# A change to a kernel

A Trainium2 kernel in raw Bass. Each change is traced through the code before it is run; then its result is given, and at the end why.

## The inputs

From the reference program:

~~~python
D_MODEL = 1024
BATCH = 1
SEQ = 512
DEPTH = 1
SGU_WIDTH = D_MODEL
SGU_GROUPS = 8
SGU_GROUP_DIM = SGU_WIDTH // SGU_GROUPS
CHUNK = 128
HEAD_DIM = 64
N_Q_HEADS = D_MODEL // HEAD_DIM
N_KV_HEADS = N_Q_HEADS // 4
Q_PER_KV = N_Q_HEADS // N_KV_HEADS
WINDOW = 128
BLOCK = 128
ROPE_DIM = HEAD_DIM // 4
ROPE_THETA = 500000.0
ATTN_WIDTH = N_Q_HEADS * HEAD_DIM
KV_WIDTH = N_KV_HEADS * HEAD_DIM
D_FF = 4 * D_MODEL
EPS = 1e-6
IN_SPLITS = (SGU_WIDTH, SGU_WIDTH, ATTN_WIDTH, KV_WIDTH, KV_WIDTH, D_MODEL, D_MODEL)
IN_WIDTH = sum(IN_SPLITS)
kernel_name = "hybrid_gated_sgu_swa_sink_block"
_drawn_inputs = setup_inputs
def setup_inputs(seed: int = 0) -> dict:
    key = jax.random.key(seed)
    ks = jax.random.split(key, 20)
    f32 = jnp.float32
    def nrm(k, shape, scale):
        return jax.random.normal(k, shape, dtype=f32) * scale
    def gain(k, shape):
        return 1.0 + 0.05 * jax.random.normal(k, shape, dtype=f32)
    x = jax.random.normal(ks[0], (BATCH, SEQ, D_MODEL), dtype=f32)
    offset = jax.random.randint(ks[1], (BATCH, 1), 0, 4096, dtype=jnp.int32)
    positions = offset + jnp.arange(SEQ, dtype=jnp.int32)[None, :]
    return {
        "x": x,
        "positions": positions,
        "w_in": nrm(ks[2], (DEPTH, D_MODEL, IN_WIDTH), D_MODEL ** -0.5),
        "ln_v_gain": gain(ks[3], (DEPTH, SGU_WIDTH)),
        "ln_v_bias": nrm(ks[4], (DEPTH, SGU_WIDTH), 0.02),
        "w_spatial": nrm(ks[5], (DEPTH, SGU_GROUPS, CHUNK, CHUNK), CHUNK ** -0.5),
        "b_spatial": gain(ks[6], (DEPTH, SGU_GROUPS, CHUNK)),
        "sinks": nrm(ks[7], (DEPTH, N_Q_HEADS), 0.5),
        "w_a": nrm(ks[8], (DEPTH, SGU_WIDTH, D_MODEL), SGU_WIDTH ** -0.5),
        "w_b": nrm(ks[9], (DEPTH, ATTN_WIDTH, D_MODEL), ATTN_WIDTH ** -0.5),
        "w_o": nrm(ks[10], (DEPTH, D_MODEL, D_MODEL), D_MODEL ** -0.5),
        "norm_mix_pre": gain(ks[11], (DEPTH, D_MODEL)),
        "norm_mix_post": gain(ks[12], (DEPTH, D_MODEL)),
        "w_ff_in": nrm(ks[13], (DEPTH, D_MODEL, D_FF), D_MODEL ** -0.5),
        "w_ff_out": nrm(ks[14], (DEPTH, D_FF, D_MODEL), D_FF ** -0.5),
        "norm_ff_pre": gain(ks[15], (DEPTH, D_MODEL)),
        "norm_ff_post": gain(ks[16], (DEPTH, D_MODEL)),
    }
def setup_inputs(seed=0):
    import zlib
    import numpy as np
    out = dict(_drawn_inputs(seed))
    spreads = {}
    factors = {'ln_v_gain': 2.96, 'ln_v_bias': 7.304, 'sinks': 8.0}
    for name, (base, spread) in spreads.items():
        noise = np.random.default_rng([zlib.crc32(name.encode()), seed]).standard_normal(out[name].shape)
        drawn = base * np.exp(spread * noise) if base else spread * noise
        out[name] = __import__('jax').numpy.asarray(drawn.astype(out[name].dtype))
    for name, factor in factors.items():
        out[name] = (out[name] * factor).astype(out[name].dtype)
    return out
~~~

## The kernel

This version passes the check below. Parts that the changes do not touch are left out, as marked.

~~~python
from contextlib import ExitStack
import numpy as np
import concourse.bass as bass
from concourse import mybir
F32 = mybir.dt.float32
F32R = mybir.dt.float32r
I32 = mybir.dt.int32
ACT = mybir.ActivationFunctionType
ALU = mybir.AluOpType
P = 128
D = 1024
S = 512
TT = S // P
KT = D // P
HD = 64
NQ = D // HD
NKV = NQ // 4
QPK = NQ // NKV
NH = NQ + 2 * NKV
ROT = HD // 4 // 2
GROUPS = 8
FF = 4 * D
IN_W = 3 * D + 2 * NKV * HD + 2 * D
EPS = 1e-6
SCRATCH = 2048
ROOT_MEAN = D ** -0.5
NEG = -1e30
WARM_UP = 40
SLOTS = 4
UNIT = KT * P
COL = 512
C_U, C_V, C_Q = 0, D, 2 * D
C_KV = C_Q + D
C_GATES = C_KV + 2 * NKV * HD
U_QKV = 0
U_SIDE = U_QKV + 12
SIDE = 3 * KT
U_VSGU = U_SIDE + SIDE
U_WB = U_VSGU + 8
U_WA = U_WB + 8
U_WO = U_WA + 8
U_FF = U_WO + 8
CHUNKS = 4
FF_UNITS = FF // P // CHUNKS
PAIRS = FF_UNITS // 2
PRODUCTS = ["P1", "P5", "P6", "P7", "P4", "P3", "P2"]
ITEMS = FF_UNITS + 2 * len(PRODUCTS)
UNITS = U_FF + CHUNKS * ITEMS
LAST_TWO = [(CHUNKS - 1, "P3"), (CHUNKS - 1, "P2")]
LEFT = {"P1": 0, "P2": 1, "P4": 2, "P5": 3, "P6": 4, "P7": 5, "P3": 6}
ROTATING = ["P1", "P6", "P4", "P2"]
SUMS = ["T1a", "T1b", "T3a", "T2a", "T2b", "T3b", "T4a", "T4b"]
def item(c, n):
    return c * ITEMS + n
def product_item(c, name, h):
    return item(c, FF_UNITS + 2 * PRODUCTS.index(name) + h)
def up_slot(m):
    n = m % FF_UNITS
    return n if n < SLOTS else n % 2
def up_loads(m):
    return U_FF // SLOTS + sum(up_slot(x) == up_slot(m) for x in range(m + 1))
def ff_unit(m):
    return item(m // FF_UNITS, m % FF_UNITS)
def _pe_counts():
    unit_done, bank_done, n = {}, {}, 0
    def columns(first, units):
        nonlocal n
        for u in range(first, first + units):
            n += 1
            unit_done[u] = bank_done[u, 0] = n
    def rows(first, units, inside=SLOTS):
        nonlocal n
        last = first + units - 1
        for u in range(first, min(first + inside, last)):
            n += 1
            unit_done[u] = n
        if inside < units:
            for t in range(TT - 1):
                n += 1
                bank_done[last, t] = n
            for u in range(first + inside, last + 1):
                n += 1
                unit_done[u] = n
            bank_done[last, TT - 1] = n
        else:
            for t in range(TT):
                n += 1
                bank_done[last, t] = n
            unit_done[last] = n
    for b in range(3):
        rows(U_QKV + b * SLOTS, SLOTS)
    columns(U_SIDE, SIDE)
    for b in range(2):
        rows(U_VSGU + b * SLOTS, SLOTS)
    columns(U_WB, KT)
    columns(U_WA, KT)
    rows(U_WO, SLOTS)
    rows(U_WO + SLOTS, SLOTS, inside=0)
    for c in range(CHUNKS):
# ... lines 100 to 115 left out
UNIT_DONE, BANK_DONE = _pe_counts()
BLOCK_COUNTS = SLOTS - 1 + TT
A_SIDE = 2 * TT
A_VSGU = A_SIDE + SIDE
A_WO = A_VSGU + 2 * TT
A_FF = A_WO + TT
V_KV = 0
V_WB = V_KV + TT
V_WA = V_WB + KT
V_WO = V_WA + KT
V_FF = V_WO + TT
Q_MIX = TT - 1
T_QK = TT
T_FF = T_QK + KT + NKV
SIDE_AHEAD = 4
STEPS = TT * NKV
SLOT_COUNT = STEPS + 2
WO_ORDER = {
# ... lines 134 to 140 left out
def _before(kind, other):
    order = WO_ORDER["act"]
    return [sum(k == other for k, _ in order[:order.index((kind, t))]) for t in range(TT)]
SQX_BEFORE, SQ_BEFORE = _before("sq", "sqx"), _before("sqx", "sq")
K_STEPS = [7] * NKV + [9] * NKV + [10] * (STEPS - 2 * NKV) + [10, 6]
def k_steps_until(slot):
    return sum(K_STEPS[:slot + 1])
def side_finished(slot):
    before = k_steps_until(slot - 1) // KT if slot else 0
    return range(SIDE_AHEAD + before, SIDE_AHEAD + k_steps_until(slot) // KT)
def mix_groups_after(unit):
    return {3: [0, 1], 4: [2, 3], 5: [4, 5], 6: [6, 7]}.get(unit, [])
def _two_pi_parts():
    rest, parts = 2 * np.pi, []
    for low in (-9, -21, -33):
        part = np.floor(rest * 2.0 ** -low) * 2.0 ** low
        parts.append(float(part))
        rest -= part
    return parts + [float(np.float32(rest))]
TWO_PI = _two_pi_parts()
ROUND = 1.5 * 2.0 ** 23
PI32 = 3.1415925
INV_FREQ = [float(np.float32(500000.0 ** (-2 * i / (2 * ROT)))) for i in range(ROT)]
def hybrid_block(nc, x, positions, w_in, ln_v_gain, ln_v_bias, w_spatial, b_spatial, sinks, w_a, w_b,
# ... lines 165 to 168 left out
    def rows(w):
        return w[0].rearrange("(k p) n -> p k n", p=P)
    w_in_v, w_a_v, w_b_v, w_o_v = rows(w_in), rows(w_a), rows(w_b), rows(w_o)
    w_ff_in_v, w_ff_out_v = rows(w_ff_in), rows(w_ff_out)
    with ExitStack() as ctx:
        def sem(name):
            return ctx.enter_context(nc.semaphore(name))
        def keep(name, shape, dt=F32):
            return ctx.enter_context(nc.sbuf_tensor(name, shape, dt))
# ... lines 178 to 181 left out
        def group(stack, spec):
            return [stack.enter_context(nc.sbuf_tensor(n, s, d)) for n, s, d in spec]
# ... lines 184 to 188 left out
        ctx.enter_context(nc.sbuf_tensor("region_a", [P, PAIRS * 11 * 2 * P], F32))
# ... lines 190 to 203 left out
        neg_sink = keep("neg_sink", [P, NQ])
        ssq = keep("ssq", [P, 6, TT])
        ssq_eps = keep("ssq_eps", [P, 2, TT])
        var_eps = keep("var_eps", [P, 5, TT])
        rstd = keep("rstd", [P, 5, TT])
        neg_half = keep("neg_half", [P, 1])
        ln_stats = keep("ln_stats", [P, TT, 2, 6])
        ln_mv = keep("ln_mv", [P, TT, 2])
# ... lines 212 to 248 left out
        ctx.enter_context(nc.sbuf_tensor("region_b", [P, 23552], F32))
        acc = ctx.enter_context(nc.psum_tensor("acc", [P, 4, COL], F32))
        aux = ctx.enter_context(nc.psum_tensor("aux", [P, 4, COL], F32))
# ... lines 252 to 265 left out
        w_mix_made = sem("w_mix_made")
        ssq_dve, ssq_act = sem("ssq_dve"), sem("ssq_act")
        ssq_x1 = sem("ssq_x1")
        half_scaled = sem("half_scaled")
# ... lines 270 to 286 left out
        down_loaded = [sem(f"down_loaded{j}") for j in range(PAIRS)]
        relu_made, sq_made, s_made, t_made = sem("relu_made"), sem("sq_made"), sem("s_made"), sem("t_made")
        op_hi_made, op_lo_made = sem("op_hi_made"), sem("op_lo_made")
        taken, merge_step = sem("taken"), sem("merge_step")
        ff_ready, ff_squared, gained, y_made = sem("ff_ready"), sem("ff_squared"), sem("gained"), sem("y_made")
        scaled, x1_stored, added = sem("scaled"), sem("x1_stored"), sem("added")
        dve_step, act_step, pool_step = sem("dve_step"), sem("act_step"), sem("pool_step")
        q_pair = (actA_hi, actA_lo)
        t_raw = w_raw[:, 2:4].rearrange("p a (j n) -> p (a j) n", n=COL)
        def right_raw(name, h):
            pairs = slice(2 * h, 2 * h + 2)
            if name in ("P5", "P6", "P4"):
                return t_raw[:, pairs]
            row, col = {"P1": (0, 0), "P7": (0, 1), "P2": (1, 0), "P3": (1, 1)}[name]
            return down_raw[:, pairs, row, col * COL:(col + 1) * COL]
        block = ctx.enter_context(nc.Block())
        def stationary(ring, j):
            return ring[:, j].rearrange("p (k n) -> p k n", k=KT)
        def moving(ring, j):
            return ring[:, j].rearrange("p (k n) -> p k n", n=COL)
        @block.sync
        def _(sp):
            def slot_free(u):
                sp.wait_ge(lo_made, u - SLOTS + 1)
            def load_columns(j, w, col):
                sp.dma_start(stationary(w_raw, j), w[:, 0:KT, col]).then_inc(w_loaded[j], 16)
            def load_rows(j, w, k, col):
                sp.dma_start(moving(w_raw, j), w[:, k:k + 2, col]).then_inc(w_loaded[j], 16)
            def load_x(t):
                sp.dma_start(x0[:, t], x_v[:, t]).then_inc(x_in[t], 16)
# ... lines 317 to 362 left out
            def load_up(m):
                c, n = divmod(m, FF_UNITS)
                if n >= SLOTS:
                    sp.wait_ge(lo_made, U_FF + ff_unit(m - 4 if n < 6 else m - 2) + 1)
                elif c == 0:
                    slot_free(U_FF + m)
                elif n < 2:
                    sp.wait_ge(lo_made, U_FF + ff_unit(c * FF_UNITS - 2 + n) + 1)
                else:
                    sp.wait_ge(lo_made, U_FF + product_item(c - 1, "P4", n - 2) + 1)
                load_columns(up_slot(m), w_ff_in_v, slice(m * P, (m + 1) * P))
            def load_down(c, j):
                if c:
                    sp.wait_ge(lo_made, U_FF + item(c, 0))
                elif j >= 2:
                    sp.wait_ge(turned, T_FF + TT)
                k = c * FF_UNITS + 2 * j
                sp.dma_start(down_raw[:, j], w_ff_out_v[:, k:k + 2, :]).then_inc(down_loaded[j], 16)
# ... lines 381 to 403 left out
        def _(pool):
            steps = [0]
            def after(ins):
                steps[0] += 1
                ins.then_inc(pool_step, 1)
                pool.wait_ge(pool_step, steps[0])
            after(nc.gpsimd.memset(neg_half[:], -0.5))
            after(nc.gpsimd.memset(ident[:], 0.0))
            nc.gpsimd.affine_select(out=ident[:], in_=ident[:], compare_op=ALU.not_equal, fill=1.0, base=0,
                                    pattern=[[-1, P]], channel_multiplier=1).then_inc(pool_consts, 1)
            def power(norm, t, signal):
                nc.gpsimd.tensor_tensor(rstd[:, norm, t:t + 1], var_eps[:, norm, t:t + 1], neg_half[:],
                                        ALU.pow).then_inc(signal, 1)
            def inv_sqrt(mean, norm, t, signal):
                after(nc.gpsimd.tensor_scalar(var_eps[:, norm, t:t + 1], mean, EPS, None, ALU.add))
                power(norm, t, signal)
            for t in range(TT):
                pool.wait_ge(ssq_act if t else ssq_dve, max(t, 1))
                inv_sqrt(ssq[:, 0, t:t + 1], 0, t, rstd_made)
            for i in range(ROT):
                last = nc.gpsimd.memset(inv_freq[:, i:i + 1], INV_FREQ[i])
# ... lines 425 to 430 left out
            def part(pT, block):
                pattern, sign, op = ([[0, QPK], [-1, P]], 1, ALU.is_gt) if block == 0 else (
                    [[0, QPK], [1, P]], -1, ALU.is_ge)
                return nc.gpsimd.affine_select(out=pT[:, block].rearrange("p (h q) -> p h q", q=P),
                                               in_=pT[:, 1].rearrange("p (h q) -> p h q", q=P), compare_op=op,
                                               fill=0.0, base=0, pattern=pattern, channel_multiplier=sign)
# ... lines 437 to 450 left out
            def halves(part, norm, t, signal):
                after(nc.gpsimd.tensor_tensor(var_eps[:, norm, t:t + 1], ssq_eps[:, part // 4, t:t + 1],
                                              ssq[:, part + 1, t:t + 1], ALU.add))
                power(norm, t, signal)
            def first_half(part, counted):
                pool.wait_ge(ssq_act, counted)
                after(nc.gpsimd.tensor_scalar(ssq_eps[:, part // 4], ssq[:, part], EPS, None, ALU.add))
            first_half(1, Q_MIX + TT)
            for kind, t in WO_ORDER["pool"]:
# ... lines 460 to 462 left out
                else:
                    pool.wait_ge(ssq_x1, t + 1)
                    inv_sqrt(ssq[:, 3, t:t + 1], 3, t, rstd_x1)
            def ff_rstd(t, squared):
                pool.wait_ge(ff_squared, squared)
                after(nc.gpsimd.tensor_tensor(var_eps[:, 4, t:t + 1], ssq_eps[:, 1, t:t + 1],
                                              ssq[:, 4, t:t + 1], ALU.add))
                power(4, t, rstd_ff)
            def ff_half(tiles, squared):
                pool.wait_ge(ff_squared, squared)
                after(nc.gpsimd.tensor_scalar(ssq_eps[:, 1, tiles], ssq[:, 5, tiles], EPS, None, ALU.add))
            def add_out(n, src, t, half):
                pool.wait_ge(scaled, n + 1)
                nc.gpsimd.dma_start(out_v[:, t, half * COL:(half + 1) * COL], src,
                                    accum_op=ALU.add).then_inc(added, 16)
            ff_half(slice(2, 4), 2)
            ff_rstd(2, 3)
# ... lines 480 to 491 left out
        def _(act):
            def round_unit(j, loads, used):
                act.wait_ge(w_loaded[j], loads)
                if used is not None:
                    act.wait_ge(pe_done, used)
                nc.scalar.activation(w_hi[:, j], w_raw[:, j], ACT.Copy).then_inc(hi_made, 1)
            def hi_of(u):
                round_unit(u % SLOTS, 16 * (u // SLOTS + 1), UNIT_DONE[u - SLOTS] if u >= SLOTS else None)
            def hi_after(i, u, per=SLOTS):
                counts = UNIT_DONE[u + per] - UNIT_DONE[u]
                round_unit(u % SLOTS, i * (16 * per // SLOTS) + 16 * (u // SLOTS + 2), i * counts + UNIT_DONE[u])
            act.dma_start(pos_i[:], pos_v, allow_slow_non_contiguous=True).then_inc(consts_in, 16)
            act.dma_start(sink_b[:], sinks[0:1, :].to_broadcast([P, NQ])).then_inc(consts_in, 16)
            def turned_tile(t):
                p = 2 * (t % 2)
                return aux[:, p:p + 2].rearrange("p a (k s) -> p (a k) s", s=P)
            def turn_hi(base, t, hi):
                act.wait_ge(turned, base + t + 1)
                nc.scalar.activation(hi[:, :, t * P:(t + 1) * P], turned_tile(t), ACT.Copy).then_inc(turned_hi, 1)
            def square(t):
                act.wait_ge(x_in[t], 16)
                if t > 1:
                    act.wait_ge(ssq_act, t - 1)
                nc.scalar.activation(probs[:].rearrange("p h k -> p (h k)"), x0[:, t], ACT.Square, scale=ROOT_MEAN,
                                     accum_out=ssq[:, 0, t:t + 1]).then_inc(ssq_act, 1)
            square(1)
            hi_of(0)
# ... lines 519 to 530 left out
            def q_out(b, t):
                act.wait_ge(pe_done, BANK_DONE[(b + 1) * SLOTS - 1, t])
                nc.scalar.activation(qk[:, t, b * 8:(b + 1) * 8, :], acc[:, t].rearrange("p (h d) -> p h d", d=HD),
                                     ACT.Copy, scale=HD ** -0.5).then_inc(acc_to_act, 1)
# ... lines 535 to 549 left out
            def side_out(n):
                act.wait_ge(pe_done, UNIT_DONE[U_SIDE + n])
                dst = gates[:, n] if n < 2 * KT else u_sb[:, n - 2 * KT]
                nc.scalar.activation(dst, acc[:, n % 2], ACT.Copy).then_inc(acc_to_act, 1)
                hi_of(U_SIDE + n + SLOTS)
# ... lines 555 to 637 left out
            def mix_square(part, t, src, signal):
                if part:
                    act.wait_ge(*part)
                nc.scalar.activation(junk_wo[:, 0:src.shape[1]], src, ACT.Square, scale=ROOT_MEAN,
                                     accum_out=ssq[:, t[0], t[1]:t[1] + 1]).then_inc(signal, 1)
            act.wait_ge(wo_in, 32)
            for t in range(TT):
# ... lines 645 to 660 left out
            def hi_up(m):
                j = up_slot(m)
                act.wait_ge(w_loaded[j], 16 * up_loads(m))
                r = ff_unit(m)
                act.wait_ge(pe_done, UNIT_DONE[U_FF + r - SLOTS])
                nc.scalar.activation(w_hi[:, r % SLOTS], w_raw[:, j], ACT.Copy).then_inc(hi_made, 1)
            def hi_down(c, name, h):
                if name == "P1":
                    act.wait_ge(down_loaded[2 * h], 16 * (c + 1))
                    act.wait_ge(down_loaded[2 * h + 1], 16 * (c + 1))
                elif name in ("P5", "P6", "P7", "P4"):
                    made = {"P5": "T1", "P6": "T2", "P7": "T3", "P4": "T4"}[name] + "ab"[h]
                    act.wait_ge(t_made, c * len(SUMS) + SUMS.index(made) + 1)
                r = product_item(c, name, h)
                act.wait_ge(pe_done, UNIT_DONE[U_FF + r - SLOTS])
                nc.scalar.activation(moving(w_hi, r % SLOTS), right_raw(name, h), ACT.Copy).then_inc(hi_made, 1)
            def hi_ahead(r):
                c, n = divmod(r + SLOTS, ITEMS)
                if c == CHUNKS:
                    return
                if n < FF_UNITS:
                    hi_up(c * FF_UNITS + n)
                else:
                    k, h = divmod(n - FF_UNITS, 2)
                    hi_down(c, PRODUCTS[k], h)
            def ff_square(n, src, half, t):
                act.wait_ge(ff_ready, n + 1)
                if n:
                    act.wait_ge(ff_squared, n)
                nc.scalar.activation(ff_act[:, 0], src, ACT.Square, scale=ROOT_MEAN,
                                     accum_out=ssq[:, 4 + half, t:t + 1]).then_inc(ff_squared, 1)
            for c in range(CHUNKS):
                for n in range(FF_UNITS):
# ... lines 694 to 700 left out
                    act.wait_ge(sq_made, m + 1)
                    if n % 2 == 0:
                        nc.scalar.activation(op_hi[:, j, 0], ff_act[:, m % 4, 0:2 * P],
                                             ACT.Copy).then_inc(op_hi_made, 1)
                    else:
                        nc.scalar.activation(op_hi[:, j, 1:3].rearrange("p a s -> p (a s)"), ff_act[:, m % 4],
                                             ACT.Copy).then_inc(op_hi_made, 1)
                        act.wait_ge(s_made, 4 * (c * PAIRS + j + 1))
                        nc.scalar.activation(op_hi[:, j, 3:7].rearrange("p a s -> p (a s)"),
                                             s_raw[:].rearrange("p a s -> p (a s)"),
                                             ACT.Copy).then_inc(op_hi_made, 1)
                for name in PRODUCTS:
                    hi_ahead(product_item(c, name, 0))
                    if c == 0 and name in ROTATING:
                        dst = {"P1": sum1, "P6": sum6, "P4": sum4, "P2": sum2}[name]
                        for p in range(2):
                            act.wait_ge(pe_done, BANK_DONE[U_FF + product_item(c, name, 1), p])
                            nc.scalar.activation(dst[:, p], acc[:, p], ACT.Copy).then_inc(taken, 1)
                    hi_ahead(product_item(c, name, 1))
                    if c == CHUNKS - 1 and name == "P3":
                        for p in range(2):
                            ff_square(p, sum6[:, p], 1, 2 + p)
                        for p in range(2):
                            ff_square(2 + p, sum4[:, p], 0, 2 + p)
            for p in range(2):
                ff_square(4 + 2 * p, sum1[:, p], 1, p)
                ff_square(5 + 2 * p, sum2[:, p], 0, p)
        @block.vector
        def _(dve):
            steps = [0]
            def after(ins):
                steps[0] += 1
                ins.then_inc(dve_step, 1)
                dve.wait_ge(dve_step, steps[0])
            def lo_of(u, j):
                dve.wait_ge(hi_made, u + 1)
                nc.vector.tensor_tensor(w_lo[:, j], w_raw[:, j], w_hi[:, j].bitcast(F32),
                                        ALU.subtract).then_inc(lo_made, 1)
            def turned_tile(t):
                p = 2 * (t % 2)
                return aux[:, p:p + 2].rearrange("p a (k s) -> p (a k) s", s=P)
            def turn_lo(base, t, hi, lo):
                dve.wait_ge(turned_hi, base + t + 1)
                at = (slice(None), slice(None), slice(t * P, (t + 1) * P))
                nc.vector.tensor_tensor(lo[at], turned_tile(t), hi[at].bitcast(F32), ALU.subtract).then_inc(turned_lo, 1)
            dve.wait_ge(x_in[0], 16)
            nc.vector.tensor_tensor_reduce(scores_sb[:].rearrange("p h k -> p (h k)"), x0[:, 0], x0[:, 0],
                                           1.0 / D, 0.0, ALU.mult, ALU.add, ssq[:, 0, 0:1]).then_inc(ssq_dve, 1)
            def norm(t):
                dve.wait_ge(rstd_made, t + 1)
                nc.vector.scalar_tensor_tensor(x0[:, t], x0[:, t], rstd[:, 0, t:t + 1], g_pre[:], ALU.mult,
                                               ALU.mult).then_inc(normed, 1)
            dve.wait_ge(g_pre_in, 16)
            norm(0)
            norm(1)
            lo_of(0, 0)
            turn_lo(0, 0, actB_hi, actB_lo)
            turn_lo(0, 1, actB_hi, actB_lo)
            lo_of(1, 1)
            norm(2)
            norm(3)
            turn_lo(0, 2, actB_hi, actB_lo)
            turn_lo(0, 3, actB_hi, actB_lo)
            lo_of(2, 2)
            lo_of(3, 3)
            def stt(o, a, s, b, op0=ALU.mult, op1=ALU.add):
                after(nc.vector.scalar_tensor_tensor(o, a, s, b, op0, op1))
            def ts(o, a, s1, s2, op0, op1=ALU.bypass):
                if s2 is None:
                    after(nc.vector.tensor_scalar(o, a, s1, None, op0))
                else:
                    after(nc.vector.tensor_scalar(o, a, s1, s2, op0, op1))
            dve.wait_ge(pool_consts, 2)
            dve.wait_ge(consts_in, 32)
            after(nc.vector.tensor_copy(pos_f[:], pos_i[:]))
            after(nc.vector.tensor_tensor(ang[:], pos_f[:].unsqueeze(2).to_broadcast([P, TT, ROT]),
                                          inv_freq[:].unsqueeze(1).to_broadcast([P, TT, ROT]), ALU.mult))
            ts(turns[:], ang[:], 1.0 / (2 * np.pi), ROUND, ALU.mult, ALU.add)
            ts(turns[:], turns[:], -ROUND, None, ALU.add)
            ts(turns_hi[:], turns[:], 2.0 ** -12, ROUND, ALU.mult, ALU.add)
            ts(turns_hi[:], turns_hi[:], -ROUND, 2.0 ** 12, ALU.add, ALU.mult)
            after(nc.vector.tensor_tensor(turns[:], turns[:], turns_hi[:], ALU.subtract))
            for part in TWO_PI:
                stt(ang[:], turns_hi[:], -part, ang[:])
                stt(ang[:], turns[:], -part, ang[:])
            for arg, shift in ((sin_arg, 0.0), (cos_arg, np.pi / 2)):
                ts(arg[:], ang[:], float(shift), None, ALU.add)
                ts(turns[:], arg[:], 1.0 / (2 * np.pi), ROUND, ALU.mult, ALU.add)
                ts(turns[:], turns[:], -ROUND, None, ALU.add)
                stt(arg[:], turns[:], -float(np.float32(2 * np.pi)), arg[:])
                stt(arg[:], turns[:], float(np.float32(2 * np.pi)) - 2 * np.pi, arg[:])
                nc.vector.tensor_scalar(arg[:], arg[:], -PI32, PI32, ALU.max, ALU.min).then_inc(angles, 1)
            after(nc.vector.tensor_scalar(neg_sink[:], sink_b[:], -1.0, None, ALU.mult))
            with dve.Fori(0, 2) as b:
                for j in range(SLOTS):
                    lo_of(b * SLOTS + (SLOTS + j), j)
            def rotate(h0, h1):
# ... lines 798 to 802 left out
                if h0:
                    dve.wait_ge(rotated, 1)
                nc.vector.tensor_tensor(x1c, r1, c, ALU.mult)
                nc.vector.tensor_tensor(x2s, r2, s, ALU.mult)
                nc.vector.tensor_tensor(x2c, r2, c, ALU.mult)
                after(nc.vector.tensor_tensor(x1s, r1, s, ALU.mult))
                nc.vector.tensor_tensor(r1, x1c, x2s, ALU.subtract)
                nc.vector.tensor_tensor(r2, x2c, x1s, ALU.add).then_inc(rotated, 1)
            lo_of(3 * SLOTS, 0)
            dve.wait_ge(sincos, 2)
# ... lines 813 to 836 left out
            for slot in range(SLOT_COUNT):
                for n in side_finished(slot):
                    lo_of(U_SIDE + n + SLOTS, n % SLOTS)
                if slot >= 2:
# ... lines 841 to 845 left out
                    for f in range(2):
                        half = slice(HD * f, HD * (f + 1))
                        src = acc[half, 2 + s % 2, 2 * P * f:2 * P * (f + 1)].rearrange("p (m q) -> p m q", m=2)
                        last = nc.vector.tensor_tensor(o_sum[half, s % 2], src, o_part[half, s % 2], ALU.add)
                    last.then_inc(o_sum_made, 1)
                if slot < STEPS:
# ... lines 852 to 855 left out
                    for h in range(QPK):
                        f, m = divmod(h, 2)
                        last = nc.vector.tensor_tensor_reduce(
                            scores_sb[:, h, off:], aux[:, f, 2 * P * m + off:2 * P * (m + 1)], mask[:, off:],
                            1.0, -3e38, ALU.add, ALU.max, row_max[:, h:h + 1])
                    last.then_inc(s_masked, 1)
                    dve.wait_ge(s_masked, s + 1)
# ... lines 863 to 865 left out
                    after(nc.vector.scalar_tensor_tensor(v2(neg_m), v2(row_max), -1.0, by_half(neg_sink),
                                                         ALU.mult, ALU.min))
                    nc.vector.tensor_tensor(v2(sink_m), by_half(sink_b), v2(neg_m), ALU.add).then_inc(m_made, 1)
                if 1 <= slot <= STEPS:
                    s = slot - 1
# ... lines 871 to 873 left out
                if slot < STEPS:
# ... lines 875 to 877 left out
                    if off == 0:
                        nc.vector.tensor_tensor(own, probs[:, :, 0:P], own, ALU.add)
                    after(nc.vector.tensor_tensor(denom2[:], denom[:], sink_e[:], ALU.add))
                    after(nc.vector.reciprocal(r_denom[:], denom2[:]))
                    for h in range(QPK):
                        last = nc.vector.tensor_scalar(own[:, h], own[:, h], r_denom[:, h:h + 1],
                                                       None, ALU.mult)
                    last.then_inc(p_normed, 1)
                if slot >= 2:
                    s = slot - 2
                    b, g = divmod(s, NKV)
                    at = (slice(None), slice(2 * g, 2 * g + 2), slice(P * b, P * b + P))
                    dve.wait_ge(o_hi_made, s + 1)
                    dve.wait_ge(o_sum_made, s + 1)
                    nc.vector.tensor_tensor(actA_lo[at], o_sum[:, s % 2], actA_hi[at].bitcast(F32),
                                            ALU.subtract).then_inc(o_lo_made, 1)
            for b in range(2):
# ... lines 895 to 903 left out
            def layer_norm(t):
                dve.wait_ge(ln_var, t + 1)
                after(nc.vector.scalar_tensor_tensor(v_sgu[:, t], v_sgu[:, t], ln_mv[:, t, 0:1], ln_g[:],
                                                     ALU.subtract, ALU.mult))
                dve.wait_ge(rstd_made, TT + t + 1)
                nc.vector.scalar_tensor_tensor(v_sgu[:, t], v_sgu[:, t], rstd[:, 1, t:t + 1], ln_b[:],
                                               ALU.mult, ALU.add).then_inc(v_normed, 1)
            for n in range(KT):
                if n < 2:
# ... lines 913 to 916 left out
                dve.wait_ge(pe_done, UNIT_DONE[U_WB + n])
                nc.vector.tensor_tensor(own, acc[:, n % 4], own, ALU.mult).then_inc(acc_to_dve, 1)
                lo_of(U_WB + n + SLOTS, n % SLOTS)
                for g in mix_groups_after(n):
# ... lines 921 to 923 left out
                    dve.wait_ge(mix_done, g + 1)
                    after(nc.vector.tensor_tensor(tmp, mixed, bias, ALU.add))
                    dve.wait_ge(u_made, g // 4 + 1)
                    u_g = u_sb[:, g].rearrange("p (c t) -> p c t", t=P)
                    nc.vector.tensor_tensor(u_g, u_g, tmp, ALU.mult).then_inc(a_made, 1)
                    dve.wait_ge(a_hi, g + 1)
                    nc.vector.tensor_tensor(actB_lo[:, g], u_sb[:, g], actB_hi[:, g].bitcast(F32),
                                            ALU.subtract).then_inc(a_lo, 1)
            dve.wait_ge(sig_made, 4)
            with dve.Fori(0, 2) as i:
                for j in range(SLOTS):
                    at = lambda k0: gates[:, bass.ds(i * SLOTS + (k0 + j), 1)].rearrange("p k s -> p (k s)")
                    dve.wait_ge(pe_done, i * SLOTS + UNIT_DONE[U_WA + j])
                    nc.vector.tensor_tensor(at(0), acc[:, j], at(0), ALU.mult).then_inc(acc_to_dve, 1)
                    dve.wait_ge(acc_to_dve, i * SLOTS + (V_WA + j + 1))
                    nc.vector.tensor_tensor(at(0), at(0), at(KT), ALU.add).then_inc(merged, 1)
                    dve.wait_ge(merged_hi, i * SLOTS + (j + 1))
                    dst = bass.ds(i * SLOTS + j, 1)
                    nc.vector.tensor_tensor(actA_lo[:, dst].rearrange("p k s -> p (k s)"), at(0),
                                            actA_hi[:, dst].rearrange("p k s -> p (k s)").bitcast(F32),
                                            ALU.subtract).then_inc(merged_lo, 1)
# ... lines 945 to 949 left out
            for t in range(TT):
                dve.wait_ge(ssq_act, Q_MIX + t + 1)
                last = nc.vector.tensor_tensor(mix[:, t, 0:COL], mix[:, t, 0:COL], g_mix_post[:, 0:COL], ALU.mult)
            last.then_inc(half_scaled, 1)
            for kind, t in WO_ORDER["dve"]:
                if kind == "mix":
                    dve.wait_ge(ssq_act, Q_MIX + TT + t + 1)
                    nc.vector.tensor_tensor(mix[:, t, COL:D], acc[:, t], g_mix_post[:, COL:D],
                                            ALU.mult).then_inc(acc_to_dve, 1)
                elif kind == "x1":
                    dve.wait_ge(rstd_mix, t + 1)
                    dve.wait_ge(acc_to_dve, V_WO + t + 1)
                    if t == 0:
                        dve.wait_ge(half_scaled, 1)
                    nc.vector.scalar_tensor_tensor(x1[:, t], mix[:, t], rstd[:, 2, t:t + 1], x1[:, t], ALU.mult,
                                                   ALU.add).then_inc(x1_made, 1)
                elif kind == "norm":
                    dve.wait_ge(rstd_x1, t + 1)
                    dve.wait_ge(x1_made, t + 1)
                    nc.vector.scalar_tensor_tensor(mix[:, t], x1[:, t], rstd[:, 3, t:t + 1], g_ff_pre[:], ALU.mult,
                                                   ALU.mult).then_inc(normed, 1)
                elif kind == "turn":
                    turn_lo(T_FF, t, actB_hi, actB_lo)
                else:
                    lo_of(U_FF + t, t)
            def lo_ahead(r):
                r += SLOTS
                c, n = divmod(r, ITEMS)
                if c == CHUNKS:
                    return
                dve.wait_ge(hi_made, U_FF + r + 1)
                if n < FF_UNITS:
                    m = c * FF_UNITS + n
                    nc.vector.tensor_tensor(w_lo[:, r % SLOTS], w_raw[:, up_slot(m)],
                                            w_hi[:, r % SLOTS].bitcast(F32), ALU.subtract).then_inc(lo_made, 1)
                else:
                    k, h = divmod(n - FF_UNITS, 2)
                    nc.vector.tensor_tensor(moving(w_lo, r % SLOTS), right_raw(PRODUCTS[k], h),
                                            moving(w_hi, r % SLOTS).bitcast(F32), ALU.subtract).then_inc(lo_made, 1)
            def weight_sum(c, name):
                h = "ab".index(name[2])
                pairs = slice(2 * h, 2 * h + 2)
                t = t_raw[:, pairs]
                b11, b12 = down_raw[:, pairs, 0, 0:COL], down_raw[:, pairs, 0, COL:D]
                b21, b22 = down_raw[:, pairs, 1, 0:COL], down_raw[:, pairs, 1, COL:D]
                o, x, y = {"T1": (t, b12, b11), "T3": (b12, b22, b12), "T2": (t, b22, t), "T4": (t, t, b21)}[name[:2]]
                if name[:2] == "T1":
                    dve.wait_ge(down_loaded[2 * h], 16 * (c + 1))
                    dve.wait_ge(down_loaded[2 * h + 1], 16 * (c + 1))
                if name[:2] in ("T2", "T4"):
                    made = {"T2": "T1", "T4": "T2"}[name[:2]] + name[2]
                    dve.wait_ge(t_made, c * len(SUMS) + SUMS.index(made) + 1)
                nc.vector.tensor_tensor(o, x, y, ALU.subtract).then_inc(t_made, 1)
            merges = [0]
            def merge(o, a, b, op=ALU.add, signal=None):
                ins = nc.vector.tensor_tensor(o, a, b, op)
                if signal is not None:
                    ins.then_inc(signal, 1)
                else:
                    merges[0] += 1
                    ins.then_inc(merge_step, 1)
            def merged_so_far():
                dve.wait_ge(merge_step, merges[0])
            for c in range(CHUNKS):
                last = c == CHUNKS - 1
                for n in range(FF_UNITS):
                    m, j = c * FF_UNITS + n, n // 2
                    f = ff_act[:, m % 4]
                    dve.wait_ge(relu_made, m + 1)
                    nc.vector.tensor_tensor(f, f, f, ALU.mult).then_inc(sq_made, 1)
                    lo_ahead(item(c, n))
                    dve.wait_ge(sq_made, m + 1)
                    if n % 2 == 0:
                        if m >= 2:
                            dve.wait_ge(op_hi_made, 3 * (c * PAIRS + j))
                        nc.vector.tensor_tensor(s_raw[:, 2], f[:, 0:2 * P], f[:, 2 * P:S],
                                                ALU.subtract).then_inc(s_made, 1)
                        if n == 2:
                            weight_sum(c, "T1a")
                        if n == 4:
                            weight_sum(c, "T1b")
                        if n == 6:
                            weight_sum(c, "T3a")
                        if n == 0 and last:
                            dve.wait_ge(taken, 8 * c)
                            merge(sum2[:], sum2[:], sum1[:])
                            merge(sum6[:], sum6[:], sum1[:])
                        dve.wait_ge(op_hi_made, 3 * (c * PAIRS + j) + 1)
                        nc.vector.tensor_tensor(op_lo[:, j, 0], f[:, 0:2 * P], op_hi[:, j, 0].bitcast(F32),
                                                ALU.subtract).then_inc(op_lo_made, 1)
                        if n == 6:
                            weight_sum(c, "T2a")
                    else:
                        e = ff_act[:, (m - 1) % 4]
                        count = 4 * (c * PAIRS + j)
                        nc.vector.tensor_tensor(s_raw[:, 0], e[:, 2 * P:S], f[:, 2 * P:S],
                                                ALU.add).then_inc(s_made, 1)
                        dve.wait_ge(s_made, count + 2)
                        nc.vector.tensor_tensor(s_raw[:, 1], s_raw[:, 0], e[:, 0:2 * P],
                                                ALU.subtract).then_inc(s_made, 1)
                        dve.wait_ge(s_made, count + 3)
                        nc.vector.tensor_tensor(s_raw[:, 3], f[:, 0:2 * P], s_raw[:, 1],
                                                ALU.subtract).then_inc(s_made, 1)
                        dve.wait_ge(op_hi_made, 3 * (c * PAIRS + j) + 2)
                        nc.vector.tensor_tensor(op_lo[:, j, 1:3].rearrange("p a s -> p (a s)"), f,
                                                op_hi[:, j, 1:3].rearrange("p a s -> p (a s)").bitcast(F32),
                                                ALU.subtract).then_inc(op_lo_made, 1)
                        dve.wait_ge(op_hi_made, 3 * (c * PAIRS + j) + 3)
                        dve.wait_ge(s_made, count + 4)
                        nc.vector.tensor_tensor(op_lo_sums[:, j].rearrange("p a s -> p (a s)"),
                                                s_raw[:].rearrange("p a s -> p (a s)"),
                                                op_hi[:, j, 3:7].rearrange("p a s -> p (a s)").bitcast(F32),
                                                ALU.subtract).then_inc(op_lo_made, 1)
                def bank_done(name, p):
                    dve.wait_ge(pe_done, BANK_DONE[U_FF + product_item(c, name, 1), p])
                def scale(o, half, t):
                    dve.wait_ge(rstd_ff, {2: 1, 3: 2}[t])
                    nc.vector.scalar_tensor_tensor(o, o, rstd[:, 4, t:t + 1],
                                                   g_ff_post[:, half * COL:(half + 1) * COL],
                                                   ALU.mult, ALU.mult).then_inc(scaled, 1)
                def gain(src, half, t):
                    cols = slice(half * COL, (half + 1) * COL)
                    dve.wait_ge(ff_ready, {(1, 0): 5, (0, 0): 6, (1, 1): 7, (0, 1): 8}[half, t])
                    nc.vector.tensor_tensor(down_raw[:, t, 0, cols], src, g_ff_post[:, cols],
                                            ALU.mult).then_inc(gained, 1)
                def add_x1(t, h):
                    cols = slice(h * COL, (h + 1) * COL)
                    dve.wait_ge(rstd_ff, 3 + t)
                    dve.wait_ge(gained, {(0, 1): 1, (0, 0): 2, (1, 1): 3, (1, 0): 4}[t, h])
                    nc.vector.scalar_tensor_tensor(x1[:, t, cols], down_raw[:, t, 0, cols], rstd[:, 4, t:t + 1],
                                                   x1[:, t, cols], ALU.mult, ALU.add).then_inc(y_made, 1)
                for name in PRODUCTS:
                    at = FF_UNITS + 2 * PRODUCTS.index(name)
                    for made in {8: ["T2b"], 10: ["T4a"]}.get(at, []):
                        weight_sum(c, made)
                    if name != "P2" or c == 0 or last:
                        lo_ahead(item(c, at))
                    if at == 10:
                        weight_sum(c, "T4b")
                    if at == 8 and not last:
                        weight_sum(c, "T3b")
                    if 0 < c and not last and name in ROTATING:
                        dst = {"P1": sum1, "P6": sum6, "P4": sum4, "P2": sum2}[name]
                        for p in range(2):
                            bank_done(name, p)
                            nc.vector.tensor_tensor(dst[:, p], acc[:, p], dst[:, p], ALU.add).then_inc(taken, 1)
                            if name == "P2" and p == 0:
                                lo_ahead(item(c, at))
                    if last and name == "P1":
                        merged_so_far()
                        for p in range(2):
                            bank_done(name, p)
                            merge(sum2[:, p], acc[:, p], sum2[:, p])
                            merge(sum6[:, p], acc[:, p], sum6[:, p], signal=taken)
                        weight_sum(c, "T3b")
                    if last and name == "P6":
                        for p in range(2):
                            bank_done(name, p)
                            merge(sum6[:, p], acc[:, p], sum6[:, p], signal=taken)
                        dve.wait_ge(taken, 8 * c + 4)
                        merge(sum1[:], acc[:, 2:4], sum6[:])
                    if last and name == "P7":
                        bank_done(name, 1)
                        merge(sum6[:], aux[:, 0:2], sum6[:])
                        merged_so_far()
                        merge(sum4[:], sum6[:], sum4[:], ALU.subtract)
                        merged_so_far()
                        for p in range(2):
                            merge(sum6[:, p], acc[:, 2 + p], sum6[:, p], signal=ff_ready)
                    if last and name == "P4":
                        merged_so_far()
                        for p in range(2):
                            bank_done(name, p)
                            ins = nc.vector.tensor_tensor(sum4[:, p], sum4[:, p], acc[:, p], ALU.subtract)
                            ins.then_inc(ff_ready, 1)
                    lo_ahead(item(c, at + 1))
            dve.wait_ge(g_ff_in, 16)
            bank_done("P3", 0)
            merge(sum1[:, 0], aux[:, 2], sum1[:, 0], signal=ff_ready)
            scale(sum6[:, 0], 1, 2)
            scale(sum4[:, 0], 0, 2)
            bank_done("P2", 0)
            merge(sum2[:, 0], acc[:, 0], sum2[:, 0], signal=ff_ready)
            scale(sum6[:, 1], 1, 3)
            scale(sum4[:, 1], 0, 3)
            gain(sum1[:, 0], 1, 0)
            bank_done("P3", 1)
            merge(sum1[:, 1], aux[:, 3], sum1[:, 1], signal=ff_ready)
            gain(sum2[:, 0], 0, 0)
            gain(sum1[:, 1], 1, 1)
            add_x1(0, 1)
            bank_done("P2", 1)
            merge(sum2[:, 1], acc[:, 1], sum2[:, 1], signal=ff_ready)
            gain(sum2[:, 1], 0, 1)
            add_x1(0, 0)
            add_x1(1, 1)
            add_x1(1, 0)
        @block.tensor
        def _(pe):
            def product(o, a, b, first, last):
                (a_hi, a_lo), (b_hi, b_lo) = a, b
                nc.tensor.matmul(o, a_hi, b_hi, start=first, stop=False)
                nc.tensor.matmul(o, a_hi, b_lo, start=False, stop=False)
                return nc.tensor.matmul(o, a_lo, b_hi, start=False, stop=last)
            def columns_unit(j, acts, bank, ks=range(KT)):
                hi, lo = stationary(w_hi, j), stationary(w_lo, j)
                for k in ks:
                    m = product(acc[:, bank], (hi[:, k], lo[:, k]), (acts[0][:, k], acts[1][:, k]),
                                k == 0, k == KT - 1)
                return m
            def rows_step(j, acts, k0, t, first, last):
                hi, lo = moving(w_hi, j), moving(w_lo, j)
                for q in range(2):
                    at = (slice(None), k0 + q, slice(t * P, (t + 1) * P))
                    m = product(acc[:, t], (acts[0][at], acts[1][at]), (hi[:, q], lo[:, q]),
                                first and q == 0, last and q == 1)
                return m
            def rows_block(acts, first_unit, units=SLOTS, bank_free=None, acts_ready=None):
                for n in range(units):
                    pe.wait_ge(lo_made, first_unit + (n + 1))
                    if acts_ready:
                        acts_ready(n)
                    for t in range(TT):
                        if n == 0 and bank_free:
                            bank_free(t)
                        m = rows_step(n % SLOTS, acts, 2 * n, t, n == 0, n == units - 1)
                        if n == units - 1 or t == TT - 1:
                            m.then_inc(pe_done, 1)
            actA, actB = (actA_hi, actA_lo), (actB_hi, actB_lo)
            def turn_tile(base, tile, t):
                pe.wait_ge(normed, (TT if base else 0) + t + 1)
                if t >= 2:
                    pe.wait_ge(turned_lo, base + t - 1)
                for k in range(KT):
                    m = nc.tensor.transpose(aux[:, 2 * (t % 2) + k // 4, (k % 4) * P:(k % 4 + 1) * P],
                                            tile[:, t, k * P:(k + 1) * P], ident[:])
                m.then_inc(turned, 1)
# ... lines 1187 to 1191 left out
            for n, t in ((0, 0), (0, 1), (1, 0), (1, 1), (0, 2), (1, 2), (0, 3), (1, 3)):
# ... lines 1193 to 1195 left out
                if t == TT - 1:
                    m.then_inc(pe_done, 1)
                if n == 1 and t < 2:
                    turn_tile(0, x0, t + 2)
            for n in (2, 3):
# ... lines 1201 to 1207 left out
            def side_k(n, k):
                if k == 0:
                    pe.wait_ge(lo_made, U_SIDE + n + 1)
                    if n < 2:
                        pe.wait_ge(acc_to_dve, V_KV + n + 1)
                    else:
                        pe.wait_ge(acc_to_act, A_SIDE + n - 1)
                m = columns_unit(n % SLOTS, actB, n % 2, [k])
                if k == KT - 1:
                    m.then_inc(pe_done, 1)
# ... lines 1218 to 1246 left out
            def turn_probs(s):
                pe.wait_ge(p_normed, s + 1)
                if s >= 2:
                    pe.wait_ge(pT_lo_made, s - 1)
                for h in range(QPK):
                    m = nc.tensor.transpose(aux[:, 2 + s % 2, P * h:P * h + P], probs[:, h, P:2 * P], ident[:])
                m.then_inc(pT_done, 1)
            def values(s):
# ... lines 1255 to 1263 left out
                for kb in range(0 if b else 1, 2):
                    o, v = acc[:, 2 + s % 2], v_pair[:, b - 1 + kb, g]
                    nc.tensor.matmul(o, v, pT_hi[:, kb], start=kb == 0 or b == 0, stop=False)
                    if b and kb == 1:
                        pe.wait_ge(pT_masked, 2 * (s - NKV) + 2)
                    m = nc.tensor.matmul(o, v, pT_lo[:, kb], start=False, stop=kb == 1)
# ... lines 1270 to 1281 left out
            def vsgu_banks(t):
                if t < 2:
                    pe.wait_ge(acc_to_act, A_VSGU - 1 + t)
                else:
                    pe.wait_ge(o_sum_made, STEPS - 3 + t)
# ... lines 1287 to 1322 left out
            def half_unit(j, tokens):
                for k in range(KT):
                    hi, lo = stationary(w_hi, j)[:, k], stationary(w_lo, j)[:, k]
                    m = product(acc[:, j, tokens], (hi, lo), (actB_hi[:, k, tokens], actB_lo[:, k, tokens]),
                                k == 0, k == KT - 1)
                return m
            for t in range(TT):
                pe.wait_ge(acc_to_act, A_WO + t + 1)
                for n in range(SLOTS):
# ... lines 1332 to 1334 left out
                    if t == TT - 1 or n == SLOTS - 1:
                        m.then_inc(pe_done, 1)
                    if t >= 2 and n == 3 - t:
                        turn_tile(T_FF, mix, t - 2)
            for j in range(SLOTS):
# ... lines 1340 to 1348 left out
            BANKS = {"P1": acc[:, 0:2], "P6": acc[:, 0:2], "P4": acc[:, 0:2], "P2": acc[:, 0:2],
                     "P5": acc[:, 2:4], "P7": aux[:, 0:2], "P3": aux[:, 2:4]}
            def bank_free(c, name, p):
                if name in ROTATING:
                    n = 2 * ROTATING.index(name) + p
                    if n < 2:
                        pe.wait_ge(relu_made, (c + 1) * FF_UNITS - 1 + p)
                    elif name == "P2" and c == CHUNKS - 1:
                        pe.wait_ge(ff_ready, 3 + p)
                    else:
                        pe.wait_ge(taken, 8 * c + n - 1)
                elif c == 0 and name == "P5":
                    pe.wait_ge(relu_made, FF_UNITS - 1 + p)
            def item_product(c, name, h, p):
                r = product_item(c, name, h)
                resident = name not in ROTATING
                for jj in range(2):
                    j = 2 * h + jj
                    left, tokens = LEFT[name], slice(p * P, (p + 1) * P)
                    a_lo = op_lo[:, j, left, tokens] if left < 3 else op_lo_sums[:, j, left - 3, tokens]
                    hi, lo = moving(w_hi, r % SLOTS)[:, jj], moving(w_lo, r % SLOTS)[:, jj]
                    m = product(BANKS[name][:, p], (op_hi[:, j, left, tokens], a_lo), (hi, lo),
                                j == 0 and (not resident or c == 0),
                                j == PAIRS - 1 and (not resident or c == CHUNKS - 1))
                return m
            def operands(c, name, h):
                pe.wait_ge(lo_made, U_FF + product_item(c, name, h) + 1)
                pe.wait_ge(op_lo_made, 3 * (c * PAIRS + 2 * h + 1) + {"P1": 1, "P4": 2, "P2": 2}.get(name, 3))
# ... lines 1377 to 1408 left out
INPUTS = ["x", "positions", "w_in", "ln_v_gain", "ln_v_bias", "w_spatial", "b_spatial", "sinks", "w_a", "w_b",
          "w_o", "norm_mix_pre", "norm_mix_post", "w_ff_in", "w_ff_out", "norm_ff_pre", "norm_ff_post"]
def kernel(**inputs):
# ... lines 1412 to 1415 left out
    for name in INPUTS:
        a = np.ascontiguousarray(inputs[name])
        arrays[f"in_{name}"] = a
        args.append(nc.dram_tensor(f"in_{name}", a.shape, mybir.dt.from_np(a.dtype), kind="ExternalInput").ap())
    result = nc.dram_tensor("out", (1, S, D), F32, kind="ExternalOutput").ap()
# ... lines 1421 to 1424 left out
~~~

## The check

Each version is built for the chip and then run in the instruction-level simulator with its race detector on. The run must end, and the outputs must be finite and agree with the reference within bounds. A version can fail by a data race, a semaphore race, a deadlock, NaN or inf, wrong values, a read of memory that it has not written, or a refusal by the build. The simulator fills memory that was never written with NaN and refuses most reads of bytes that still belong to an earlier tile.

## Change 1, to the kernel above

~~~diff
--- before.py
+++ after.py
@@ -745,7 +745,7 @@
                 nc.vector.tensor_tensor(lo[at], turned_tile(t), hi[at].bitcast(F32), ALU.subtract).then_inc(turned_lo, 1)
             dve.wait_ge(x_in[0], 16)
             nc.vector.tensor_tensor_reduce(scores_sb[:].rearrange("p h k -> p (h k)"), x0[:, 0], x0[:, 0],
-                                           1.0 / D, 0.0, ALU.mult, ALU.add, ssq[:, 0, 0:1]).then_inc(ssq_dve, 1)
+                                           1.0 / D, neg_half[:, 0:1], ALU.mult, ALU.add, ssq[:, 0, 0:1]).then_inc(ssq_dve, 1)
             def norm(t):
                 dve.wait_ge(rstd_made, t + 1)
                 nc.vector.scalar_tensor_tensor(x0[:, t], x0[:, t], rstd[:, 0, t:t + 1], g_pre[:], ALU.mult,
~~~

### Trace

1. One hunk, in the vector block. The second scalar of the first `tensor_tensor_reduce` changes from the immediate `0.0` to the operand `neg_half[:, 0:1]`. Buffers touched: `neg_half` ([P, 1], F32, SBUF) gains a read on the Vector engine; `x0[:, 0]`, `scores_sb` and `ssq[:, 0, 0:1]` are as before. No semaphore, wait or index changes.

2. Who writes `neg_half`? The Pool block begins with `after(nc.gpsimd.memset(neg_half[:], -0.5))`. That helper does `ins.then_inc(pool_step, 1)` and `pool.wait_ge(pool_step, steps[0])`, so the write is signalled on `pool_step`, value 1, and awaited by Pool alone. The printed vector block never waits on `pool_step`.

3. What precedes the changed instruction on the Vector engine? Only `dve.wait_ge(x_in[0], 16)`. `x_in[0]` is incremented by `load_x(0)`: `sp.dma_start(x0[:, t], x_v[:, t]).then_inc(x_in[t], 16)`, issued by SP. Does that load wait for Pool? The body of `load_x` shows no wait; its call site lies in lines 317 to 362, left out. A Pool wait in front of the first input load would be needed to order the two, and no printed line gives one.

4. Is there another path from the memset to this read? `pool_consts` is incremented by the `affine_select` on `ident`, after the memset has been awaited, so a wait on `pool_consts` would cover `neg_half`. The first printed vector wait on it is `dve.wait_ge(pool_consts, 2)`, which stands after `norm(0)` through `lo_of(3, 3)`, far behind the changed instruction. `rstd_made` comes from Pool too, but `dve.wait_ge(rstd_made, t + 1)` in `norm(0)` also follows. Neither orders the new read.

5. Does the reverse order hold anywhere? Pool's first wait on Vector is `pool.wait_ge(ssq_act if t else ssq_dve, max(t, 1))` at t = 0, that is `ssq_dve` >= 1. It comes after the memset in Pool's stream, so it does not hold the memset back. Write and read are unordered in both directions: a write on Pool and a read on Vector of the same 4 bytes in each partition.

6. What happens in time? The memset is the first Pool instruction and is short; `x0[:, 0]` is a 512 KiB DMA. The Trainium skill's DMA page puts a roughly constant 2 µs on each transfer before its semaphore completes. So on a usual schedule the memset lands first and the value read is -0.5, not NaN. Distance in time is no ordering, however; the race detector looks for the missing edge.

7. Is the operand legal? `neg_half[:, 0:1]` is [P, 1] F32 in SBUF, and the skill's Vector page allows a per-partition [P, 1] scalar operand. The other scalar, `1.0 / D`, stays an immediate. The argument being replaced is the reduction's initial value, beside `ALU.mult, ALU.add`. Whether this builder takes an access pattern in that place is not shown: every printed `tensor_tensor_reduce` passes a number (`0.0` here, `-3e38` in the scores loop). A refusal is possible, but no printed line states one.

8. What would the value do if the race were ignored? `ssq[:, 0, 0]` would become mean(x²) - 0.5 for tile 0. With x drawn from a unit normal the mean is near 1.0, so the result is near 0.5. Pool forms `var_eps` = 0.5 + 1e-6 and `rstd` near 1.414 in place of 1.0. Is the power argument still positive? The mean over 1024 squares has a spread near 0.044, so 0.5 is about eleven spreads away; no negative base and no NaN arise.

9. Does the factor 1.41 cancel? `norm(0)` scales `x0[:, 0]` by it; the projections of tokens 0 to 127 grow by 1.41. u, q, k, v and both gates scale, the gates pass through a sigmoid, and scores grow by about 2 before a softmax with sinks. The layer norm acts on the v branch only. The later `norm_mix_post` is an RMS norm and removes a common scale, but not the changes in softmax and gates. Values of the first 128 tokens would be wrong.

10. Neighbours on Vector: no instruction was added, so order and counts on `ssq_dve` (1) are unchanged. `neg_half` is written only once in the printed lines, and `power` only reads it, so no later write collides with the new read.

11. Weighing. Two faults stand: an unordered Pool write against the Vector read of `neg_half`, present on every schedule unless an unseen wait precedes `load_x(0)`, and wrong values for tile 0. The race is met at the first Vector compute instruction, long before the comparison of outputs. A refusal of the operand by the build would come earlier still, but rests on unseen builder behaviour. The forecast is a data race on `neg_half`, with wrong values behind it.

Verdict before the run: it fails with a data race (chance of passing: 2 in 100).

### Result

The version failed with a data race.

~~~text
RaceCondition: Single-core race (core 0)
READ(neg_half) without proper synchronization with prior op WRITE(neg_half) which is Pool instruction #5, but this READ is only synchronized with Pool instructions through #4.
Prior Instruction I-473 :  PL Memset out=[dt.float32@neg_half_set:[[1, 128], [1, 1]]] mode=Const constant=3204448256  update:S[pool_step]++1
Current Instruction I-1895 : DVE TENSOR_TENSOR_REDUCE wait:S[x_in0]>=16 out=[dt.float32@scores_sb_set:[[1024, 128], [1, 1024]], dt.float32@ssq_set:[[24, 128], [1, 1]]] in=[dt.float32@x0_set:[[4096, 128], [1, 1024]], dt.float32@x0_set:[[4096, 128], [1, 1024]], dt.float32@neg_half_set:[[1, 128], [1, 1]], 0.0009765625] isa_opcode=174 verify=True op_name=TENSOR_TENSOR_REDUCE rd1_en=True subdim=0 shape=CustomDveShape.TTSS imm2=0.0 row=1 perf_max=0 stateful=False 
~~~

## Trying a fix

Steps 2 to 5 found it: DVE `I-1895` reads `neg_half` knowing Pool only through #4, while the memset `I-473` is #5. The repair must await `pool_step` 1 and, for the bias of step 8, return 0.5 to tile 0's mean before the power.

~~~diff
--- before.py
+++ after.py
@@ -415,10 +415,10 @@
                 nc.gpsimd.tensor_tensor(rstd[:, norm, t:t + 1], var_eps[:, norm, t:t + 1], neg_half[:],
                                         ALU.pow).then_inc(signal, 1)
-            def inv_sqrt(mean, norm, t, signal):
-                after(nc.gpsimd.tensor_scalar(var_eps[:, norm, t:t + 1], mean, EPS, None, ALU.add))
+            def inv_sqrt(mean, norm, t, signal, eps=EPS):
+                after(nc.gpsimd.tensor_scalar(var_eps[:, norm, t:t + 1], mean, eps, None, ALU.add))
                 power(norm, t, signal)
             for t in range(TT):
                 pool.wait_ge(ssq_act if t else ssq_dve, max(t, 1))
-                inv_sqrt(ssq[:, 0, t:t + 1], 0, t, rstd_made)
+                inv_sqrt(ssq[:, 0, t:t + 1], 0, t, rstd_made, EPS if t else EPS + 0.5)
             for i in range(ROT):
                 last = nc.gpsimd.memset(inv_freq[:, i:i + 1], INV_FREQ[i])
@@ -744,4 +744,5 @@
                 at = (slice(None), slice(None), slice(t * P, (t + 1) * P))
                 nc.vector.tensor_tensor(lo[at], turned_tile(t), hi[at].bitcast(F32), ALU.subtract).then_inc(turned_lo, 1)
+            dve.wait_ge(pool_step, 1)
             dve.wait_ge(x_in[0], 16)
             nc.vector.tensor_tensor_reduce(scores_sb[:].rearrange("p h k -> p (h k)"), x0[:, 0], x0[:, 0],
~~~

The memset is the first instruction to raise `pool_step`, and Pool waits for each count, so 1 proves that write and closes no cycle. For t = 0, adding `EPS + 0.5` restores the mean plus `EPS` up to rounding. The main risk is the reduction's treatment of its seed: if `1.0 / D` also scales it, the correction is wrong. A left-out reader of `ssq[:, 0, 0]` is a smaller risk. Passing is likely. Chance of passing: 86 in 100.

The patched version passed the check.

The pass confirms the wait and the correction only together; no run tested either alone, and the patched version was not run on a chip. The wait cures the race, and `EPS + 0.5` agrees with a seed added unscaled. The reduction keeps its SBUF operand, but its effect is cancelled, and its overlap with the memset is given up. The vector block could instead add 0.5 to `ssq[:, 0, 0:1]` before signalling `ssq_dve`.

## Why change 1 failed

The deciding rule is in the overview of the Trainium skill: engines run in parallel and are ordered only by semaphores. Before the change, `0.0` was an immediate, so in this instruction the Vector engine read nothing that Pool had written. In the printed lines only Pool's `power` read `neg_half`, behind the awaited `pool_step`.

A chip has no order between the two accesses of the failing version either. A late memset would leave the reduce with whatever those bytes held; a timely one would feed it -0.5 where 0.0 belongs. Neither case was run.

The trace in hindsight. The forecast was right. Steps 2 to 5 decided it and hold. One detail of step 6 does not hold: the memset is the first instruction of the printed Pool block, but the message counts it as Pool instruction #5, so it is not the first Pool instruction; the verdict does not rest on this. The recount holds: 128 × 1024 × 4 bytes is 512 KiB, sqrt(2/1024) is about 0.044, and 0.5 is about eleven of those.

Step 3 left open a Pool wait before `load_x(0)` in left-out lines; the message closes it, since the read is ordered only through Pool #4. Step 7's doubt about a build refusal is closed too, as I-1895 was built with the operand.

Step 8's offset of -0.5 is supported by the patched version: it keeps the operand, adds 0.5 back in Pool and agrees with the reference. The wrong values of step 9 were not run, since the race ended the failing run first.

To carry over. When an immediate becomes an SBUF operand, find the engine that writes those bytes and check that the reading engine has already passed a wait covering that write. Neither a later wait in its stream nor a short memset beside a long DMA orders that read. Then check the value: an ordered read of -0.5 in place of 0.0 still needs a correction.
